# A change to a kernel

A Trainium2 kernel in raw Bass. Each change is traced through the code before it is run; then its result is given, and at the end why.

## The inputs

From the reference program:

~~~python
D_MODEL = 1024
BATCH = 1
SEQ = 256
DEPTH = 2
MEM_LEN = 256
DA_HEADS = 8
DA_HEAD_DIM = 64
DA_V_DIM = 2 * DA_HEAD_DIM
DA_WIDTH = DA_HEADS * DA_V_DIM
QK_WIDTH = DA_HEADS * 2 * DA_HEAD_DIM
LAMBDA_INIT_SCALE = 0.1
CONV_WIDTH = 512
CONV_K = 3
MEM_HEADS = 4
MEM_HEAD_DIM = 128
MEM_WIDTH = MEM_HEADS * MEM_HEAD_DIM
N_BRANCH = 3
ROPE_THETA = 10000.0
Q_BLOCK = 128
N_EXPERTS = 16
N_GROUPS = 4
EXPERTS_PER_GROUP = N_EXPERTS // N_GROUPS
TOP_K = 2
D_FF_EXPERT = 512
EXPERT_BLOCK = 128
LN_EPS = 1e-5
RMS_EPS = 1e-5
DEEPNORM_ALPHA = (2 * DEPTH) ** 0.25
DEEPNORM_BETA = (8 * DEPTH) ** -0.25
IN_SIZES = (QK_WIDTH, QK_WIDTH, DA_WIDTH, CONV_WIDTH, CONV_WIDTH, CONV_WIDTH, MEM_WIDTH, N_BRANCH * D_MODEL)
IN_COLS = sum(IN_SIZES)
IN_SPLITS = tuple(sum(IN_SIZES[:i + 1]) for i in range(len(IN_SIZES) - 1))
CTX_LEN = 256
GRID_W = 64
HEAD_DIM = 64
A_Q_HEADS = 6
A_KV_HEADS = 2
F_GROUPS = 4
F_GROUP_CH = 64
C_Q_HEADS = 6
C_KV_HEADS = 2
WINDOW = 128
NORM_EPS = 1e-6
def setup_inputs(seed=0):
    out = dict(first_inputs(seed))
    for name, value in second_inputs(seed + 1).items():
        if name != "x":
            out[name + "_2"] = value
    return out
def setup_inputs(seed=0):
    import zlib
    import numpy as np
    out = dict(_drawn_inputs(seed))
    spreads = {}
    factors = {'mem': 3.428,
     'lambda_q1': 8.0,
     'lambda_k1': 2.909,
     'lambda_q2': 6.58,
     'lambda_k2': 6.841,
     'diff_subln_g': 8.0,
     'w_mem_kv': 3.347,
     'w_br_mem': 3.481,
     'router_bias': 8.0,
     'b_ada_2': 3.621,
     'g_mix_2': 4.895,
     'q_norm_2': 8.0,
     'k_norm_2': 8.0,
     'sink_2': 8.0}
    for name, (base, spread) in spreads.items():
        noise = np.random.default_rng([zlib.crc32(name.encode()), seed]).standard_normal(out[name].shape)
        drawn = base * np.exp(spread * noise) if base else spread * noise
        out[name] = __import__('jax').numpy.asarray(drawn.astype(out[name].dtype))
    for name, factor in factors.items():
        out[name] = (out[name] * factor).astype(out[name].dtype)
    return out
~~~

## The kernel

This version passes the check below. Parts that the changes do not touch are left out, as marked.

~~~python
from contextlib import ExitStack, contextmanager
import math
import concourse.bass as bass
from concourse import mybir
ALU = mybir.AluOpType
ACT = mybir.ActivationFunctionType
F32 = mybir.dt.float32
I32 = mybir.dt.int32
AX_X = mybir.AxisListType.X
P = 128
D = 1024
DC = D // P
T = 256
TC = T // P
DEPTH = 2
HEADS = 8
MEM_HEADS = 4
# ... lines 18 to 25 stand in the diff
FF1 = 512
FF2 = 2816
FC2 = FF2 // P
FU2 = FC2 // 2
FK2 = FC2 // 2
# ... lines 31 to 40 stand in the diff
SLOTS = 64
PAIRS = EXPERTS // 2
RING = 6
# ... lines 44 to 78 left out
    def next(self, name, n=1):
        self.k[name] = self.k.get(name, 0) + n
        return self.value(name)
# ... lines 82 to 85 left out
        before = dict(self.k)
# ... lines 87 to 96 left out
def build(nc, a, out):
    ctx = ExitStack()
    with ctx:
        def sb(name, shape, dt=F32):
            return ctx.enter_context(nc.sbuf_tensor(name, shape, dt))
        def sem(name):
            return ctx.enter_context(nc.semaphore(name))
# ... lines 104 to 106 left out
        s_ctx_loaded = sem("context_loaded")
# ... lines 108 to 111 left out
        s_loaded = [sem(f"slot{i}_loaded") for i in range(RING)]
        s_free = sem("slots_free")
        s_full = {"act": sem("psum_full_for_act"), "dve": sem("psum_full_for_dve")}
# ... lines 115 to 132 left out
        s_xtok = sem("token_rows_ready")
# ... lines 134 to 139 left out
        s_logit_max = sem("logit_max_ready")
        s_logit_exp = sem("logit_exp_ready")
# ... lines 142 to 155 left out
        s_ctx = sem("context_modulated")
# ... lines 157 to 162 left out
        s_unit_read = sem("unit_products_read")
# ... lines 164 to 169 stand in the diff
        s_late_root = sem("late_root_ready")
# ... lines 171 to 183 left out
        X = sb("X", [P, DC, 2 * T])
        memT = sb("memT", [P, DC, T])
        AR = sb("arena", [P, 18432])
# ... lines 187 to 189 left out
        before = sb("before", [P, P])
# ... lines 191 to 215 left out
        tiny = sb("tiny", [P, 64])
        rounds_i = sb("rounds_i", [1, 1], I32)
        wsums = sb("wsums", [P, 2 * TC * D])
        vmem = sb("vmem", [P, TC, CONV])
        hctx = wsums[:, 0:DC * T].rearrange("p (c t) -> p c t", c=DC)
        xres = wsums[:, DC * T:DC * T + TC * D].rearrange("p (a d) -> p a d", a=TC)
        def view(start, *shape):
            n = 1
            for s in shape:
                n *= s
            v = AR[:, start:start + n]
            if len(shape) == 2:
                v = v.rearrange("p (a b) -> p a b", a=shape[0])
            elif len(shape) == 3:
                v = v.rearrange("p (a b c) -> p a b c", a=shape[0], b=shape[1])
            return v
# ... lines 232 to 239 left out
        cbT = qmT = view(6144, CC, T)
        ccT = view(7168, CC, T)
        kmT = [view(7168, CC, T), memT[:, 0:CC, :]]
        zT = view(8192, CC, T + TAPS - 1)
        oT = view(11272, HEADS, T)
        ymT = view(13320, MEM_HEADS, T)
        gates = view(9224, TC, D)
# ... lines 247 to 253 stand in the diff
        probT1 = [view(10248 + 512 * i, 4, P) for i in range(2)]
        tmp1, tmp2 = view(16392, T), view(16648, T)
        part = view(17920, 512)
        xtok = view(0, TC, D)
# ... lines 258 to 260 left out
        acc = view(8192, TC, D)
# ... lines 262 to 272 left out
        pj = view(4096, 12, 2 * T)
# ... lines 274 to 284 left out
        late_sums = view(4096, 16, P)
        late_rows = view(6144, TC, D)
        o_t1, o_t2, o_t4 = (view(4096 + KH * T * i, KH, T) for i in range(3))
        mix_rows = [view(8192 + D * i, D // T, T) for i in range(2 * TC)]
        mix_diag, down_diag = view(9224, 16, P), view(0, 16, P)
        late_g = [view(6144 + 512 * i, 512) for i in range(TC)]
        late_sig = [view(7168 + 512 * i, 512) for i in range(TC)]
        late_ff = view(8192, FC2, T)
        late_hid = [view(15360 + 512 * i, 512) for i in range(TC)]
        out_tok = view(4096, TC, D)
# ... lines 295 to 315 left out
        ff_sums = [view(13824, 12, P), wsums[:, 0:TC * D].rearrange("p (k t) -> p k t", t=P), late_sums]
# ... lines 317 to 322 left out
        bank = [banks[:, i, :] for i in range(8)]
        block = ctx.enter_context(nc.Block())
        def lncol(which, l, c, n=1):
# ... lines 326 to 331 left out
        def _(sp):
# ... lines 333 to 335 left out
            sp.sem_inc(s_free, RING)
            at = [0]
            held_by = {s: s - RING for s in range(RING)}
            def block_of(name, row):
                return a[name][ds(row, 1)].rearrange("a p n -> (a p) n")
            def tile(src, slot=None, start=0):
                s = at[0] % RING if slot is None else slot
                sp.wait_ge(s_free, RING + held_by[s] + 1)
                held_by[s] = at[0]
                at[0] += 1
# ... lines 346 to 353 stand in the diff
                        sp.wait_ge(s_params, PARAM_DMAS * 16)
                    src = block_of("w_in", l * 16 + c)
                    if l == 0 and i == 0:
                        sp.dma_start(ring[:, 0, 0:TILE // 2], src[:, 0:TILE // 2]).then_inc(s_half_tile, 16)
                        sp.dma_start(ring[:, 0, TILE // 2:TILE], src[:, TILE // 2:TILE]).then_inc(s_loaded[0], 16)
# ... lines 359 to 365 left out
                        tile(block_of("w_mem_kv", l * 2 + c))
# ... lines 367 to 369 left out
                for c in (14, 15):
                    tile(block_of("w_in", l * 16 + c))
                tile(block_of("w_br_mem", l))
                for c in (10, 11):
                    tile(block_of("w_in", l * 16 + c))
# ... lines 375 to 380 stand in the diff
                            tile(block_of(name, l * EXPERTS + pr * 2 + e))
                if l == DEPTH - 1:
                    sp.wait_ge(s_ctx, 1)
# ... lines 384 to 387 left out
                    sp.dma_start(memT[:, 4:8, :], a["dft_channels_rope"]).then_inc(s_tables2, 16)
# ... lines 389 to 391 left out
                with sp.If(more >= 1):
                    sp.wait_ge(s_free, at[0] + RING)
                    settle(sp)
                    with sp.Fori(1, T // SLOTS) as rd:
                        with sp.Fori(0, PAIRS) as pr:
                            base = (l * (T // SLOTS - 1) + rd - 1) * PAIRS + pr
                            for i, name in enumerate(("w_exp_gate", "w_exp_up", "w_exp_down")):
                                for e in range(2):
                                    src = block_of(name, l * EXPERTS + pr * 2 + e)
                                    dst = ring[:, 2 * i + e, :]
                                    sp.dma_start(dst, src).then_inc(o_loaded, 16)
                            sp.wait_ge(o_loaded, base * 96 + 96)
                            settle(sp)
                            sp.wait_ge(o_used, base + 1)
# ... lines 406 to 412 stand in the diff
            for u in range(FU2):
# ... lines 414 to 424 left out
                tile(a["w_in_2"][3 + c], late.pop(0))
# ... lines 426 to 432 left out
            for n in range(TC):
                sp.wait_ge(s_final, n + 1)
                sp.dma_start(out[P * n:P * n + P, :], view(4096 + D * n, D)).then_inc(s_out, 16)
# ... lines 436 to 492 left out
        def _(pe):
# ... lines 494 to 498 left out
            def mm(out, weights, moving, start, stop, more=False):
                ins = nc.tensor.matmul(out, weights, moving, start=start, stop=stop)
                if unsent[0] and (more or not stop):
                    ins.then_inc(s_free, unsent[0])
                    unsent[0] = 0
                return ins
# ... lines 505 to 508 left out
            def free(b):
                if b in last:
                    pe.wait_ge(*last.pop(b))
            def full(ins, b, who):
                ins.then_inc(s_full[who], 1)
                last[b] = (s_read[who], C.next("read_" + who))
# ... lines 515 to 527 left out
            def next_tile(slot=None):
                s = at[0] % RING if slot is None else slot
                at[0] += 1
                pe.wait_ge(s_loaded[s], C.next(f"loaded{s}", 16))
                return s
            def used(n=1):
                unsent[0] += n
            def slot(s, k, n):
                return ring[:, s, 0:k * n].rearrange("p (k n) -> p k n", k=k)
            def feature_product(w, chunk, src, nt, who, kc=DC, normed=False, turned=False):
                b = ring_bank(who)
                for k in range(kc):
                    if normed:
                        pe.wait_ge(s_norm, C.next("norm"))
                    if turned:
                        row_chunk(k)
                    ins = mm(bank[b][:, 0:nt], w[:, k, chunk * P:chunk * P + P], src[:, k, 0:nt],
                             start=(k == 0), stop=(k == kc - 1))
                full(ins, b, who)
# ... lines 547 to 611 left out
            def turned_merged(tc, half):
                pe.wait_ge(s_merged, C.next("merged"))
                transposes([merged[:, tc, (4 * half + j) * P:(4 * half + j + 1) * P] for j in range(4)],
                           ring_bank("act"), "act")
                return last[(turn["act"] - 1) % 2]
# ... lines 617 to 671 left out
            def gain_row(diag, bs):
                pe.wait_ge(s_late_diag, C.next("late_diag"))
                for half in range(2):
                    b = ring_bank("act") if bs == (0, 1) else bs[half]
                    free(b)
                    full(mm(bank[b][:], ones[:], diag[:, 4 * half:4 * half + 4, :], start=True, stop=True), b, "act")
# ... lines 678 to 744 left out
            def expert_pairs():
# ... lines 746 to 756 left out
                def scatter(pr):
                    pe.wait_ge(*yex_copied[pr])
                    for i in range(2 * TC):
# ... lines 760 to 762 left out
                        width = 512 if i else 256
# ... lines 764 to 779 left out
                for pr in range(PAIRS):
# ... lines 781 to 820 left out
                    used(2)
                    yex_copied.append(last[6])
                def last_scatter():
# ... lines 824 to 833 stand in the diff
                for k in range(DC):
                    ins = mm(bank[b][:, (n % 2) * T:(n % 2) * T + T], in2[n // 4][:, k, (n % 4) * P:(n % 4) * P + P],
                             hctx[:, k, :], start=(k == 0), stop=(k == DC - 1))
                if n % 2:
                    full(ins, b, "act")
            pe.wait_ge(s_consts, 1)
            pe.wait_ge(s_ones, 1)
            def turned_input(n, who):
                for c in range(0, DC, 2):
                    b = ring_bank(who)
                    for cc in range(2):
                        for tc in range(TC):
                            ins = nc.tensor.transpose(bank[b][:, cc * T + tc * P:cc * T + tc * P + P],
                                                      raw[n][:, tc, (c + cc) * P:(c + cc) * P + P], ident[:])
                    full(ins, b, who)
                return last[b]
# ... lines 850 to 875 left out
            turned_input("mem", "act")
            def turned_keys(tc):
# ... lines 878 to 888 stand in the diff
                    tile_features(X, T, "dve")
# ... lines 890 to 896 stand in the diff
                tile_features(X, T, "dve")
# ... lines 898 to 904 stand in the diff
                tile_features(X, T, "act")
                if l == 0:
                    turned_keys(1)
# ... lines 908 to 913 stand in the diff
                        free(0)
# ... lines 915 to 929 left out
                exped, copied, summed = {}, {}, None
                for s in range(len(UNITS1) + 3):
# ... lines 932 to 949 left out
                    if summed:
                        fold(summed)
                        summed = None
# ... lines 953 to 973 left out
                    if s == ADA_STEPS[-1]:
                        partial_sums(ADA_TILES - 1)
                        summed = last[0]
                pe.wait_ge(s_exp, exped[len(UNITS1) - 1])
# ... lines 978 to 990 stand in the diff
                        if tc == 0:
                            w.append(slot(next_tile(), DC, 512))
                        if tc == 0 and t == 1:
                            turned.append(turned_merged(1, 1))
                            turned.append(turned_merged(1, 0))
                        b = ring_bank("dve")
                        for k in range(DC):
                            if tc + t == 0 and k == 0:
                                pe.wait_ge(*turned[0])
                            if tc + t == 0 and k == 2:
                                turned.append(turned_merged(0, 1))
                            if tc + t == 0 and k == 4:
                                pe.wait_ge(*turned[1])
                            if tc and t + k == 0:
                                pe.wait_ge(*turned[3])
# ... lines 1006 to 1011 left out
                def logits(tc):
                    at_ = EXPERTS * tc
                    mm(bank[4][:, at_:at_ + EXPERTS], ones[0:1, :], rbias[0:1, :], start=True, stop=False)
                    for i, k in enumerate(NORM_ORDER):
                        norm_chunk(k)
# ... lines 1017 to 1035 stand in the diff
                mm(bank[5][:, 16:32], ones[:], onehot[0][:, 0, :], start=True, stop=False)
                full(mm(bank[5][:, 16:32], before[:], onehot[0][:, 1, :], start=False, stop=True), 5, "dve")
# ... lines 1038 to 1043 stand in the diff
                with pe.If(more < 1):
                    last_scatter()
# ... lines 1046 to 1061 left out
                settle(pe)
                def normed_rows_turned():
# ... lines 1064 to 1082 stand in the diff
                ll, hl, hh, lh = weights
                t1, t2, t4 = sums
# ... lines 1085 to 1101 left out
                product(0, x_[:, lo, :], ll, lo_ready).then_inc(s_full["act"], 1)
# ... lines 1103 to 1127 left out
            def mix_units(out_of, fourier_out):
                def heads(k):
# ... lines 1130 to 1133 left out
                def other_heads(k):
                    if k == 1:
                        pe.wait_ge(*out_of[1])
                for u in range(2):
                    w = slot(next_tile(3 + u), DC, 512)
                    quarters = (w[:, 0:KH, 0:T], w[:, KH:DC, 0:T], w[:, KH:DC, T:2 * T], w[:, 0:KH, T:2 * T])
                    row_unit(quarters, h2, (o_t1, o_t2, o_t4), KH, lo_ready=heads if u == 0 else None,
                             hi_ready=other_heads if u == 0 else None,
# ... lines 1142 to 1201 left out
            def hidden_turned(u, tc):
                pe.wait_ge(s_late_hid, 2 * u + tc + 1)
                free(7)
                for j in range(LATE_UNITS[u][2]):
                    ins = nc.tensor.transpose(bank[7][:, j * P:j * P + P], late_hid[tc][:, j * P:j * P + P], ident[:])
                ins.then_inc(s_full["act"], 1)
                last[7] = (s_late_ff, 2 * u + tc + 1)
            def late_unit(src, sums, wa, wb, kh, width, summed, begins=True, ends=True,
                          lo_ready=None, hi_ready=None, after_first=None, after_second=None, after_third=None):
# ... lines 1211 to 1238 left out
                pe.wait_ge(s_row_sums, summed)
# ... lines 1240 to 1252 left out
            def late_tail(out_of, fourier_out):
                rows = h2[:, :, 0:T]
                def heads(k):
# ... lines 1256 to 1259 left out
                def other_heads(k):
# ... lines 1261 to 1267 stand in the diff
                    s = next_tile(late.pop(0))
                    wa = ring[:, s, 0:DC * width].rearrange("p (k n) -> p k n", k=DC)
                    if width == 512:
                        wb = slot(next_tile(late.pop(0)), DC, 512)
# ... lines 1272 to 1292 stand in the diff
                release()
            late = list(LATE_SLOTS)
            for l in range(DEPTH):
# ... lines 1296 to 1300 left out
                for t in range(3):
                    w = slot(next_tile(late.pop(0)), DC, 512) if l else in2[t]
                    for c in range(4):
# ... lines 1304 to 1307 left out
                        feature_product(w, c, h2, proj_tokens(l, n) if l else T, "act", normed=(n + l == 0),
                                        turned=(l > 0 and n in (0, 3)))
# ... lines 1310 to 1416 left out
        def _(act):
# ... lines 1418 to 1446 left out
            def done(ins):
                ins.then_inc(s_read["act"], 1)
            def copy_chunk(dst, n=T, func=ACT.Copy, scale=1.0):
                done(fn(dst, take()[:, 0:n], func, scale=scale))
# ... lines 1451 to 1456 left out
            def table_of(func):
                act.drain()
                fn(tiny[:, 60:61], ones[:, 0:1], func)
            def row_norm(src, t0, t1):
                act.wait_ge(s_var, C.next("var"))
                fn(rstd[:, t0:t1].unsqueeze(2), moments[:, t0:t1, 1:2], ACT.Sqrt, bias=ln_eps[:]).then_inc(s_sqrt, 1)
                act.wait_ge(s_moments, C.next("moments"))
                for tc in range(t0, t1):
                    fn(src[:, tc, 0:512], src[:, tc, 0:512], ACT.Identity, scale=rstd[:, tc:tc + 1],
                       bias=nbias[:, tc:tc + 1]).then_inc(s_rows_a, 1)
            def turned_rows(which, l, tc, b=6):
                act.wait_ge(s_full["act"], C.next("full_act"))
                for c in range(DC // 2):
                    fn(X[:, c, tc * P:tc * P + P], bank[b][:, c * P:c * P + P], ACT.Identity,
                       scale=lncol(which, l, c), bias=lncol(which + 1, l, c)).then_inc(s_norm, 1)
# ... lines 1472 to 1476 left out
            def first_product():
                act.wait_ge(s_full["act"], C.next("full_act"))
                n = C.next("unit", 6)
                if n > 6:
                    act.wait_ge(s_unit_read, n - 10)
                nc.scalar.copy(unit_first, bank[0][:]).then_inc(s_first, 1)
# ... lines 1483 to 1504 left out
            def expert_pairs():
# ... lines 1506 to 1510 left out
                for pr in range(PAIRS):
# ... lines 1512 to 1518 left out
                    act.wait_ge(s_full["act"], C.next("full_act"))
# ... lines 1520 to 1522 left out
                    for nh in range(2):
                        act.wait_ge(s_full["act"], C.next("full_act"))
# ... lines 1525 to 1528 left out
            for c, b in enumerate(FIRST_BANKS):
                act.wait_ge(s_full["act"], C.next("full_act"))
                done(nc.scalar.copy(cbT[:, c, :], bank[b][:, 0:T]))
            act.wait_ge(s_angle, 1)
            fn(cosT[:], ang[:, 1, :], ACT.Sin).then_inc(s_angle, 1)
            fn(sinT[:], ang[:, 0, :], ACT.Sin).then_inc(s_angle, 1)
# ... lines 1535 to 1541 left out
            fn(lamsum, lamsum, ACT.Exp).then_inc(s_lam_exp, 1)
            fn(tiny[:, 16:32], tiny[:, 0:16], ACT.Sigmoid).then_inc(s_lam_exp, 1)
            def keys_copied(l, tc):
# ... lines 1545 to 1554 stand in the diff
                        fn(hctx[:, c, :], hctx[:, c, :], ACT.Identity, scale=gmod[:, c, 1:2], bias=ada[:, 0, c, 1:2])
                    act.drain().then_inc(s_ctx, 1)
# ... lines 1557 to 1574 left out
                for s in range(len(UNITS1) + 2):
                    if 0 <= s - 2:
                        what, _, n = UNITS1[s - 2]
                        n = 4 if what == "mem" else n
                        act.wait_ge(s_full["act"], C.next("full_act"))
# ... lines 1580 to 1587 left out
                    if s == ADA_STEPS[-1]:
                        act.wait_ge(s_full["act"], C.next("full_act"))
                        done(nc.scalar.copy(part, bank[0][:]))
                act.wait_ge(s_heads, C.next("heads"))
                heads = [(view(2048 + 512 * i, 512), oT[:, 2 * i:2 * i + 2, :].rearrange("p a t -> p (a t)"))
# ... lines 1593 to 1604 left out
                if l == 0:
                    act.dma_start(raw["ctx_2"], a["ctx_2"].rearrange("(c p) d -> p c d", p=P)).then_inc(s_ctx_loaded, 16)
# ... lines 1607 to 1609 left out
                for tc in range(TC):
                    row_norm(xres, tc, tc + 1)
                    turned_rows(0, l, tc)
                table_of(ACT.Exp)
# ... lines 1614 to 1627 stand in the diff
                more = act.value_load(rounds_i[0:1, 0:1])
                with act.If(more < 1):
                    act.drain().then_inc(s_sig, PAIRS * N_OVER)
                    act.sem_inc(s_read["act"], OVER_INC["read_act"] * N_OVER)
                    act.sem_inc(s_full["act"], OVER_INC["full_act"] * N_OVER)
# ... lines 1633 to 1636 left out
                            expert_pair(pr)
                if l == DEPTH - 1:
# ... lines 1639 to 1649 stand in the diff
            def modulate(nt, shift):
# ... lines 1651 to 1657 left out
            def row_first_copied(w=512):
                act.wait_ge(s_full["act"], C.next("full_act"))
                act.wait_ge(s_unit_read, C.next("unit", 6) - 10)
                nc.scalar.copy(first_p[:, 0:w], bank[0][:, 0:w]).then_inc(s_first, 1)
            def rows_normed(j, rows):
# ... lines 1663 to 1666 left out
                fn(rstd[:].unsqueeze(2), moments[:, :, 0:1], ACT.Sqrt, scale=1.0 / D,
                   bias=tiny[:, 62:63]).then_inc(s_late_root, 1)
# ... lines 1669 to 1672 left out
            def row_chunks(j, banks_, l, shift):
                for tc in range(TC):
                    act.wait_ge(s_full["act"], C.next("full_act"))
# ... lines 1676 to 1716 left out
            def late_tail():
# ... lines 1718 to 1727 left out
                def turned(tc):
# ... lines 1729 to 1732 left out
                def hidden_turned(u):
                    _, c0, n = LATE_UNITS[u]
                    for tc in range(TC):
                        act.wait_ge(s_full["act"], C.next("full_act"))
                        nc.scalar.copy(late_ff[:, c0:c0 + n, tc * P:tc * P + P],
                                       bank[7][:, 0:n * P].rearrange("p (k t) -> p k t", k=n)).then_inc(s_late_ff, 1)
# ... lines 1739 to 1749 left out
                for u, (width, _, _) in enumerate(LATE_UNITS):
# ... lines 1751 to 1753 left out
                    for tc in range(TC):
                        act.wait_ge(s_late_gate, C.next("late_gate"))
                        fn(late_sig[tc][:, 0:width], late_g[tc][:, 0:width], ACT.Sigmoid).then_inc(s_sig, 1)
# ... lines 1757 to 1761 left out
            def context_copy(i):
                act.wait_ge(s_full["act"], C.next("full_act"))
                src = bank[CTX_BANKS[i]][:].rearrange("p (c t) -> p c t", c=2)
                n = 2 * i
                if n == 4:
                    nc.scalar.copy(pj[:, 4, T:2 * T], src[:, 0, :])
                    ins = fn(pj[:, 5, T:2 * T], src[:, 1, :], ACT.Copy, scale=0.125)
                else:
                    ins = fn(pj[:, n:n + 2, T:2 * T], src, ACT.Copy, scale=0.125 if n == 6 else 1.0)
                done(ins)
            act.drain()
            act.wait_ge(s_norm_v, 2 * DEPTH * DC)
            squares2(h2, T)
# ... lines 1775 to 1784 stand in the diff
                    copy_chunk(pj[:, n, 0:m], m, scale=0.125 if n in (5, 6, 7) else 1.0)
                def turned_values(kind):
                    copy_chunk(vt2[:, kind, :, :].rearrange("p a b -> p (a b)"), 512)
# ... lines 1788 to 1792 left out
                for n in range(4):
                    m = proj_tokens(l, n)
                    fn(squares_h[:, n, 0:m], pj[:, n, 0:m], ACT.Square).then_inc(s_square, 1)
# ... lines 1796 to 1841 left out
        def _(dve):
# ... lines 1843 to 1851 left out
            def filled():
                dve.wait_ge(s_full["dve"], C.next("full_dve"))
            def done(ins):
                ins.then_inc(s_read["dve"], 1)
# ... lines 1856 to 1868 left out
            def row_sum(src, sums, i, kh=KH):
                lo, hi, first, second = slice(0, kh), slice(kh, 2 * kh), slice(0, P), slice(P, T)
                part_ = lambda i: sums[:, kh * i:kh * i + kh, :]
                a, b, op = ((src[:, lo, second], src[:, hi, second], ALU.add), (part_(0), src[:, lo, first], ALU.subtract),
                            (src[:, lo, first], src[:, lo, second], ALU.subtract),
                            (src[:, hi, first], part_(1), ALU.subtract))[i]
                drain()
                tt(part_(i), a, b, op)
                if i == 3:
                    drain().then_inc(s_row_sums, 1)
# ... lines 1879 to 1937 left out
            def turned_rows(which, l, tc, b=7):
                filled()
                for c in range(DC // 2, DC):
                    tsc(X[:, c, tc * P:tc * P + P], bank[b][:, (c - 4) * P:(c - 3) * P], lncol(which, l, c),
                        lncol(which + 1, l, c), ALU.mult, ALU.add).then_inc(s_norm_v, 1)
# ... lines 1943 to 2023 left out
            def conditions():
# ... lines 2025 to 2033 left out
                    v.tensor_copy(qk_norm[:, 1, l:l + 1], vecC[:, 44 + l:45 + l])
# ... lines 2035 to 2041 stand in the diff
                        drain().then_inc(s_keys, 1)
                unit(UNIT_SLOTS[l][3], lambda tc, half: (key_rows, vmem)[half][:, tc, :], each=key_row,
                     second_filled=second_filled)
            for l in range(DEPTH):
                for dst, scale in ((qT, 0.125), (kT, 1.0)):
                    for h in range(HEADS):
# ... lines 2048 to 2055 left out
                        if l == DEPTH - 1 and dst is kT:
                            tt(hctx[:, h, :], X[:, h, T:2 * T], part[:, 0:T], ALU.mult).then_inc(s_scaled, 1)
# ... lines 2058 to 2095 left out
                for s in range(len(UNITS1) + 3):
                    if s < len(UNITS1):
# ... lines 2098 to 2100 left out
                        if what == "diff":
                            c0 = n * P - P
# ... lines 2103 to 2231 left out
                dve.wait_ge(s_logit_exp, C.next("logit_exp"))
# ... lines 2233 to 2255 left out
                v.tensor_copy(rounds_i[:], tiny[0:1, 57:58])
                drain().then_inc(s_rounds, 1)
# ... lines 2258 to 2265 stand in the diff
                with dve.If(more < 1):
# ... lines 2267 to 2271 left out
                with dve.Else():
# ... lines 2273 to 2279 left out
                            expert_pair()
# ... lines 2281 to 2293 stand in the diff
                    if scale0 is not None:
# ... lines 2295 to 2297 left out
                for c in range(DC):
                    if scale0 is not None:
                        tt(h2[:, c, 0:nt], X[:, c, 0:nt], root2[:, 0:nt], ALU.mult).then_inc(s_scaled, 1)
# ... lines 2301 to 2310 stand in the diff
                tt(sums[1], a11, a21, ALU.subtract)
# ... lines 2312 to 2397 left out
            def mix_units():
# ... lines 2399 to 2416 left out
                rows_normed(1, mix_rows)
# ... lines 2418 to 2424 stand in the diff
                    needed = [(s_, 16 * counts[s_]) for s_ in places[2:]]
                    weights = []
                    for s_ in places:
                        start = down_late if s_ == 5 else 0
                        weights.append(ring[:, s_, start:start + FK2 * T].rearrange("p (k n) -> p k n", k=FK2))
                    def loaded():
                        for s_, n in needed:
                            dve.wait_ge(s_loaded[s_], n)
# ... lines 2433 to 2435 left out
                    row_unit(u, weights, gain_rows, loaded=loaded, x_done=u, c_done=u,
                             gains_ready=(None, None) if u else (lambda: dve.wait_ge(s_gain_rows, 1),
                                                                lambda: dve.wait_ge(s_gain_rows, 2)),
                             filler=None if u else (lambda: modulation(1, 4, 8)), x_normed=x_normed if u else None)
                rows_normed(1, down_rows)
                row_chunks(1, CTX_TURN_BANKS, 1, 0)
            def seven_products():
# ... lines 2443 to 2446 left out
                dve.wait_ge(s_free, RING + before2)
# ... lines 2448 to 2753 left out
    heads = np.zeros((P, 1, 2 * P))
# ... lines 2755 to 2765 left out
TILED = {"w_in": 512, "w_mem_kv": 512, "w_br_attn": 512, "w_br_conv": D, "w_br_mem": D, "w_out": 512, "w_ada_2": 512,
# ... lines 2767 to 2771 left out
        for k0, n0 in ((0, 0), (FK2, 0), (FK2, T), (0, T)):
# ... lines 2773 to 2776 left out
    width = TILED[name]
# ... lines 2778 to 2783 left out
    rows = k // P
# ... lines 2785 to 2795 left out
    for width, c, _ in LATE_UNITS:
# ... lines 2797 to 2800 left out
    rows = down.reshape(FC2, P, D).transpose(1, 0, 2)
    tiles = []
    for c0, kh in DOWN_BLOCKS:
# ... lines 2804 to 2827 left out
~~~

## The check

Each version is built for the chip and then run in the instruction-level simulator with its race detector on. The run must end, and the outputs must be finite and agree with the reference within bounds. A version can fail by a data race, a semaphore race, a deadlock, NaN or inf, wrong values, a read of memory that it has not written, or a refusal by the build. The simulator fills memory that was never written with NaN and refuses most reads of bytes that still belong to an earlier tile.

## Change 1, to the kernel above

~~~diff
--- before.py
+++ after.py
@@ -18,8 +18,10 @@
 CONV = 512
 CC = CONV // P
 TAPS = 3
-UNIT_AT = ((6, 9, 11, 12, 27, 30, 32), (6, 11, 13, 0, 27, 30, 32))
-ROWS_SUMMED = 5
+UNIT_AT = ((6, 9, 11, 12, 27, 30, 32), (5, 10, 12, None, 26, 29, 31))
+TILES1 = (85, 84)
+ROWS_SUMMED = (0, 5)
+ROWS_SUMMED1 = 9
 FIRST_TILES = ((6, 7, 0, 1, 2, 3, 4, 5, 8, 12, 13), (0, 1, 2, 3, 4, 5, 6, 7, 8, 12, 13))
 EXPERTS = 16
 PER_GROUP = 4
@@ -31,10 +33,11 @@
 KH = DC // 2
 DOWN_PLACES = ((2, 0, 1, 5), (2, 1, 5, 0))
 X_BANKS, CTX_TURN_BANKS = ((7, 0), (3, 2)), ((7, 6), (3, 2))
+FILL_BANKS = (3, 2)
 FIRST_BANKS = (0, 1, 4, 5)
 LN2_BANKS = ((7, 6), (4, 5))
 LOAD_PAIR = 3
-UNIT_SLOTS = [[(84 * l + i) % 6 for i in UNIT_AT[l]] for l in range(DEPTH)]
+UNIT_SLOTS = [[i if i is None else (TILES1[0] * l + i) % 6 for i in UNIT_AT[l]] for l in range(DEPTH)]
 LATE_SLOTS = [(2, 0, 1, 3, 4, 5)[i % 6] for i in range(3 + 2 + FU2 + 6)]
 LATE_UNITS = tuple((512, 4 * u, 4) for u in range(FU2 // 2)) + ((256, 4 * (FU2 // 2), 2),)
 DOWN_BLOCKS = ((0, 3), (6, 4), (14, 4))
@@ -164,6 +167,7 @@
         s_row_sums = sem("row_sums_ready")
         s_tile_sums = sem("tile_sums_ready")
         s_keys = sem("memory_key_rows_ready")
+        s_kmem = sem("second_memory_keys_in_place")
         s_late_diag = sem("late_gate_diagonals_ready")
         s_late_gain = sem("late_final_gain_loaded")
         s_late_rows = sem("late_rows_summed")
@@ -247,7 +251,9 @@
         merged = view(14344, TC, D)
         mergedT = view(0, DC, T)
         conv_sums, key_rows = view(7168, 8, P), view(13320, TC, CONV)
-        mem_sums = [view(11272, 16, P), wsums[:, TC * D:2 * TC * D].rearrange("p (k t) -> p k t", t=P)]
+        mem_sums = view(11272, 16, P)
+        keys_next = wsums[:, TC * D:TC * D + CC * T].rearrange("p (c t) -> p c t", c=CC)
+        early_ctx = view(16896, 4, T)
         x_sums1, x_sums2, o_sums = (view(at_, 16, P) for at_ in (11272, 4096, 6144))
         unit_first, unit_two, unit_three, unit_done = (view(at_, 512) for at_ in (16904, 16392, 17416, 4096))
         probs1 = [view(9224 + 512 * i, 2, 2 * P) for i in range(2)]
@@ -346,8 +352,7 @@
                 sp.dma_start(ring[:, s, start:start + src.shape[1]], src).then_inc(s_loaded[s], 16)
             for l in range(DEPTH):
                 if l:
-                    for c in (0, 1):
-                        tile(block_of("w_mem_kv", l * 2 + c))
+                    tile(block_of("w_mem_kv", l * 2))
                 for i, c in enumerate(FIRST_TILES[l]):
                     if l == 0 and i == 2:
                         sp.dma_start(raw["mem"], a["mem"].rearrange("(c p) d -> p c d", p=P)).then_inc(s_inputs, 16)
@@ -375,6 +380,7 @@
                 for name in ("w_br_attn", "w_out"):
                     for c in (0, 1):
                         tile(block_of(name, l * 2 + c))
+                tile(a["w_in_2"][0] if l == DEPTH - 1 else block_of("w_mem_kv", (l + 1) * 2 + 1))
                 for pr in range(PAIRS):
                     for name in ("w_exp_gate", "w_exp_up", "w_exp_down"):
                         for e in range(2):
@@ -406,7 +412,7 @@
                             settle(sp)
                 with sp.Else():
                     sp.sem_inc(o_loaded, 96 * PAIRS * (T // SLOTS - 1))
-            for c in range(3):
+            for c in (1, 2, 0):
                 tile(a["w_in_2"][c], c)
             for c in range(2):
                 tile(a["w_out_2"][c], 3 + c)
@@ -824,10 +830,10 @@
                     scatter(PAIRS - 1)
                     pe.wait_ge(*last.pop(0))
                 return more, last_scatter
-            in2 = []
+            in2 = [slot(c, DC, 512) for c in range(3)]
             def context_chunk(n):
                 if n % 4 == 0:
-                    in2.append(slot(next_tile(), DC, 512))
+                    next_tile(n // 4)
                 b = CTX_BANKS[n // 2]
                 if n % 2 == 0:
                     free(b)
@@ -878,11 +884,9 @@
                 pe.wait_ge(s_keys, C.next("keys"))
                 transposes([key_rows[:, tc, h * P:h * P + P] for h in range(MEM_HEADS)], ring_bank("act"), "act")
             def memory_unit(l, summed, between=None):
-                unit(memT, mem_sums[l], summed=summed, between=between, last_but_one=lambda: turned_keys(0))
+                unit(memT, mem_sums, summed=summed, between=between, last_but_one=lambda: turned_keys(0))
             for l in range(DEPTH):
                 tile_features(X, T, "dve", fresh=(l > 0))
-                if l:
-                    turned_keys(1)
                 if l == DEPTH - 1:
                     norm_sums([hctx[:, c, :] for c in range(DC)], T, mean_d, 5, s_square)
                 for t in range(3):
@@ -890,7 +894,7 @@
                 if l:
                     for tc in range(TC):
                         token_rows(tc)
-                unit(X, x_sums1, summed=ROWS_SUMMED * l + 1 + l)
+                unit(X, x_sums1, summed=ROWS_SUMMED[l] + 1)
                 if l:
                     tile_features(X, T, "act")
                     tile_features(X, T, "act")
@@ -898,7 +902,7 @@
                 unit(X, x_sums1)
                 release()
                 pe.wait_ge(s_conv, C.next("conv"))
-                unit(cbT, conv_sums, summed=ROWS_SUMMED * l + 2 + l, kh=CC // 2,
+                unit(cbT, conv_sums, summed=ROWS_SUMMED[l] + 2, kh=CC // 2,
                      width=512 if l else 256)
                 if l == 0:
                     memory_unit(l, 3)
@@ -908,6 +912,8 @@
                 all_read()
                 pe.wait_ge(s_cond, 1)
                 pe.wait_ge(s_unit_read, C.value("unit_read"))
+                if l:
+                    pe.wait_ge(s_kmem, 1)
                 def partial_sums(t):
                     w = slot(next_tile(), DC, 512)
                     if t == 0:
@@ -978,13 +984,13 @@
                 def head_sums():
                     for hp in range(HEADS // 2):
                         norm_sums([view(2048 + 512 * hp, 512)], 512, mean_d, 4 + hp % 2, s_square)
-                unit(X, x_sums2, summed=ROWS_SUMMED * l + 4, between=head_sums)
+                unit(X, x_sums2, summed=ROWS_SUMMED[l] + 4 - l, between=head_sums)
                 token_blocks(ymT)
                 unit(X, x_sums2)
                 release()
                 pe.wait_ge(s_attn_out, C.next("attn_out"))
                 turned = []
-                unit(oT, o_sums, summed=ROWS_SUMMED * l + 5, last_but_one=lambda: turned.append(turned_merged(0, 0)))
+                unit(oT, o_sums, summed=ROWS_SUMMED[l] + 5 - l, last_but_one=lambda: turned.append(turned_merged(0, 0)))
                 w = []
                 for tc in range(TC):
                     for t in range(2):
@@ -1017,19 +1023,33 @@
                         ins = mm(bank[4][:, at_:at_ + EXPERTS], X[:, k, tc * P:tc * P + P], wr[:, k, :],
                                  start=False, stop=(i == DC - 1))
                     return ins
+                if l == DEPTH - 1:
+                    pe.wait_ge(s_ctx, 1)
+                w_fill = slot(next_tile(), DC, 512)
+                def filler(f, k0, k1):
+                    b = FILL_BANKS[f]
+                    if k0 == 0:
+                        free(b)
+                    if l < DEPTH - 1:
+                        for k in range(k0, k1):
+                            ins = mm(bank[b][:], memT[:, k, f * P:f * P + P], w_fill[:, k, :],
+                                     start=(k == 0), stop=(k == DC - 1))
+                    else:
+                        for i in range(2 * k0, 2 * k1):
+                            c, k = divmod(i, DC)
+                            ins = mm(bank[b][:, c * T:c * T + T], w_fill[:, k, (2 * f + c) * P:(2 * f + c) * P + P],
+                                     hctx[:, k, :], start=(k == 0), stop=(k == DC - 1))
+                    if k1 == DC:
+                        full(ins, b, "act")
                 free(4)
+                filler(0, 0, 4)
+                turned_rows(xres, 1)
                 logits(0)
-                turned_rows(xres, 1)
+                full(logits(1), 4, "dve")
                 token_rows(0)
-                full(logits(1), 4, "dve")
                 token_rows(1)
                 xtok_copied = (s_read["act"], C.value("read_act"))
-                if l == 0:
-                    pe.wait_ge(s_ctx_loaded, 16)
-                    turned_input("ctx_2", "act")
-                else:
-                    for j in range(2):
-                        gain_row(mix_diag[:, 8 * j:8 * j + 8, :], (0, 1))
+                filler(0, 4, DC)
                 pe.wait_ge(s_chosen, C.next("chosen"))
                 free(5)
                 mm(bank[5][:, 0:16], before[:], onehot[0][:, 0, :], start=True, stop=True)
@@ -1038,6 +1058,14 @@
                 free(6)
                 mm(bank[6][:, 0:16], ones[:], onehot[0][:, 0, :], start=True, stop=False)
                 full(mm(bank[6][:, 0:16], ones[:], onehot[0][:, 1, :], start=False, stop=True), 6, "dve")
+                if l == 0:
+                    pe.wait_ge(s_ctx_loaded, 16)
+                    turned_input("ctx_2", "act")
+                else:
+                    for j in range(2):
+                        gain_row(mix_diag[:, 8 * j:8 * j + 8, :], (0, 1))
+                filler(1, 0, DC)
+                used()
                 pe.wait_ge(*xtok_copied)
                 more, last_scatter = expert_pairs()
                 begun = (dict(C.k), dict(last), unsent[0])
@@ -1064,19 +1092,24 @@
                     for tc in range(TC):
                         turned_rows(acc, tc, LN2_BANKS[tc])
                 if l == DEPTH - 1:
-                    pe.wait_ge(s_ctx, 1)
-                    context_chunk(0)
-                    context_chunk(2)
+                    context_chunk(4)
+                    context_chunk(6)
                     normed_rows_turned()
                 else:
-                    memory_unit(l + 1, 1 + ROWS_SUMMED * (l + 1), normed_rows_turned)
-            for n in (1, 3):
+                    w = slot(next_tile(), DC, 512)
+                    for c in range(MEM_HEADS):
+                        if c == 2:
+                            normed_rows_turned()
+                        feature_product(w, c, memT, T, "act")
+                    used()
+            for n in (5, 7):
                 context_chunk(n)
             C.next("norm", DC)
             for c in range(DC):
                 square_step(h2, c, T, 4)
-            for n in range(4, 12):
+            for n in range(8, 12):
                 context_chunk(n)
+            next_tile(0)
             pe.wait_ge(s_tables2, 64)
             def row_unit(weights, tokens, sums, kh, lo_ready=None, hi_ready=None, sums_ready=None, each_used=None,
                          after_second=None, after_fourth=None, after_fifth=None):
@@ -1261,7 +1294,7 @@
                     if k == 1:
                         pe.wait_ge(*out_of[1])
                 wa, wb = (slot(next_tile(late.pop(0)), DC, 512) for half in range(2))
-                late_unit(rows, late_sums, wa, wb, KH, 512, ROWS_SUMMED * DEPTH + 1, lo_ready=heads, hi_ready=other_heads)
+                late_unit(rows, late_sums, wa, wb, KH, 512, ROWS_SUMMED1 + 1, lo_ready=heads, hi_ready=other_heads)
                 used(2)
                 rows_turned(row_parts(late_rows[:, 0, :]), (7, 6))
                 for u, (width, c0, nc_) in enumerate(LATE_UNITS):
@@ -1272,21 +1305,21 @@
                     else:
                         wb = ring[:, s, DC * width:2 * DC * width].rearrange("p (k n) -> p k n", k=DC)
                     if u == 0:
-                        late_unit(rows, late_sums, wa, wb, KH, width, ROWS_SUMMED * DEPTH + 2,
+                        late_unit(rows, late_sums, wa, wb, KH, width, ROWS_SUMMED1 + 2,
                                   lo_ready=row_chunk, hi_ready=lambda k: row_chunk(KH + k),
                                   after_second=lambda: rows_turned(row_parts(late_rows[:, 1, :]), (7, 6)))
                     elif width == 512:
-                        late_unit(rows, late_sums, wa, wb, KH, width, ROWS_SUMMED * DEPTH + 2, after_first=lambda: hidden_turned(u - 1, 0),
+                        late_unit(rows, late_sums, wa, wb, KH, width, ROWS_SUMMED1 + 2, after_first=lambda: hidden_turned(u - 1, 0),
                                   after_second=lambda: hidden_turned(u - 1, 1))
                     else:
-                        late_unit(rows, late_sums, wa, wb, KH, width, ROWS_SUMMED * DEPTH + 2, after_second=lambda: hidden_turned(u - 1, 0),
+                        late_unit(rows, late_sums, wa, wb, KH, width, ROWS_SUMMED1 + 2, after_second=lambda: hidden_turned(u - 1, 0),
                                   after_third=lambda: hidden_turned(u - 1, 1))
                     used(2 if width == 512 else 1)
                 u = len(LATE_UNITS) - 1
                 for b, (c0, kh) in enumerate(DOWN_BLOCKS):
                     wa, wb = (slot(next_tile(late.pop(0)), 2 * kh, 512) for half in range(2))
                     pe.wait_ge(s_late_ff, (4, 8, 12)[b])
-                    late_unit(late_ff[:, c0:c0 + 2 * kh, :], ff_sums[b], wa, wb, kh, 512, ROWS_SUMMED * DEPTH + 3 + b, begins=(b == 0),
+                    late_unit(late_ff[:, c0:c0 + 2 * kh, :], ff_sums[b], wa, wb, kh, 512, ROWS_SUMMED1 + 3 + b, begins=(b == 0),
                               ends=(b == 2), after_first=(lambda: hidden_turned(u, 0)) if b == 0 else None,
                               after_second=(lambda: hidden_turned(u, 1)) if b == 0 else None)
                     used(2)
@@ -1545,10 +1578,8 @@
                 done(nc.scalar.copy(kmT[l][:, :, tc * P:tc * P + P], take()[:].rearrange("p (h t) -> p h t", h=MEM_HEADS)))
             for l in range(DEPTH):
                 if l == DEPTH - 1:
-                    keys_copied(l, 0)
                     for c in range(DC):
                         fn(hctx[:, c, :], X[:, c, T:2 * T], ACT.Square).then_inc(s_square, 1)
-                    keys_copied(l, 1)
                     root(part[:, 0:T])
                     for c in range(DC):
                         act.wait_ge(s_scaled, C.next("scaled"))
@@ -1614,14 +1645,20 @@
                 for i in range(2 * TC):
                     copy_chunk(xtok[:, i // 2, 512 * (i % 2):512 * (i % 2) + 512], 512)
                 act.drain().then_inc(s_xtok, 1)
+                def filler_copied(f):
+                    act.wait_ge(s_full["act"], C.next("full_act"))
+                    dst = early_ctx[:, 2 * f:2 * f + 2, :].rearrange("p a t -> p (a t)") if l else vmem[:, f, :]
+                    done(nc.scalar.copy(dst, bank[FILL_BANKS[f]][:]))
+                filler_copied(0)
+                act.wait_ge(s_logit_max, C.next("logit_max"))
+                fn(tiny[:, 34:36], tiny[:, 34:36], ACT.Exp).then_inc(s_logit_exp, 1)
+                table_of(ACT.Sigmoid)
                 if l == 0:
                     input_turned(X, T)
                 else:
                     for i in range(2 * 2):
                         copy_chunk(gain_rows[i // 2][:, 512 * (i % 2):512 * (i % 2) + 512], 512)
-                act.wait_ge(s_logit_max, C.next("logit_max"))
-                fn(tiny[:, 34:36], tiny[:, 34:36], ACT.Exp).then_inc(s_logit_exp, 1)
-                table_of(ACT.Sigmoid)
+                filler_copied(1)
                 expert_pairs()
                 act.wait_ge(s_rounds, C.next("rounds"))
                 settle(act)
@@ -1639,11 +1676,17 @@
                     act.dma_start(ln_gain, a["ln2_g"][l, :].partition_broadcast(P)).then_inc(s_ln_rows, 16)
                     act.dma_start(ln_bias, a["ln2_b"][l, :].partition_broadcast(P)).then_inc(s_ln_rows, 16)
                 table_of(ACT.Sqrt)
+                row_norm(acc, 0, TC)
                 if l < DEPTH - 1:
-                    first_product()
-                row_norm(acc, 0, TC)
+                    for c in range(2):
+                        copy_chunk(keys_next[:, c, :])
                 for tc in range(TC):
                     turned_rows(2, l, tc, LN2_BANKS[tc][1])
+                if l < DEPTH - 1:
+                    for c in range(2, MEM_HEADS):
+                        copy_chunk(keys_next[:, c, :])
+                    act.drain()
+                    nc.scalar.copy(kmT[l + 1], keys_next).then_inc(s_kmem, 1)
             def squares2(dst, nt):
                 for c in range(DC):
                     fn(dst[:, c, 0:nt], X[:, c, 0:nt], ACT.Square).then_inc(s_square, 1)
@@ -1775,10 +1818,11 @@
             for l in range(DEPTH):
                 nt = tokens2(l)
                 if l == 0:
-                    context_copy(0)
-                    context_copy(1)
+                    context_copy(2)
+                    context_copy(3)
                     modulate(T, lambda c, j: ada[:, 0, c, j:j + 1])
-                    for i in range(2, 6):
+                    nc.scalar.copy(pj[:, 0:4, T:2 * T], early_ctx)
+                    for i in range(4, 6):
                         context_copy(i)
                 def raw_copy(n):
                     m = proj_tokens(l, n) if l else T
@@ -2035,7 +2079,7 @@
                 drain().then_inc(s_cond, 1)
             def memory_summed(l):
                 for i in range(4):
-                    row_sum(memT, mem_sums[l], i)
+                    row_sum(memT, mem_sums, i)
             def memory_unit(l, second_filled=False):
                 def key_row(tc, half, c):
                     if half == 0:
@@ -2258,8 +2302,6 @@
                 dve.wait_ge(s_xtok, C.next("xtok"))
                 tsc(acc, xtok, ALPHA, None, ALU.mult)
                 drain()
-                if l < DEPTH - 1:
-                    memory_summed(l + 1)
                 expert_pairs()
                 more = dve.value_load(rounds_i[0:1, 0:1])
                 begun = dict(C.k)
@@ -2281,13 +2323,9 @@
                     for i in range(2 * TC):
                         row_stats(acc, i // 2, i % 2)
                 row_norm(acc, 0, TC)
-                if l < DEPTH - 1:
-                    filled()
                 for tc in range(TC):
                     turned_rows(2, l, tc, LN2_BANKS[tc][0])
                 C.next("norm", 2 * DC)
-                if l < DEPTH - 1:
-                    memory_unit(l + 1, second_filled=True)
             dve.wait_ge(s_tables2, 64)
             def rms(nt, which, l, scale0, b=0):
                 for c in range(DC):
@@ -2301,10 +2339,11 @@
                     else:
                         stt(h2[:, c, 0:nt], X[:, c, 0:nt], lncol(which, 0, c), root2[:, 0:nt], ALU.mult, ALU.mult) \
                             .then_inc(s_norm, 1)
-            before2 = DEPTH * 84
+            before2 = sum(TILES1)
+            loads = lambda s_: (before2 - s_ + RING - 1) // RING
             def held(u):
                 s_ = u % 3
-                dve.wait_ge(s_loaded[s_], 16 * (before2 // RING + 1 + u // 3 + 1))
+                dve.wait_ge(s_loaded[s_], 16 * (loads(s_) + 1 + u // 3 + 1))
                 return ring[:, s_, :].rearrange("p (k n) -> p k n", k=DC)
             def sums_but_last(w, sums):
                 a11, a21, a22 = w[:, 0:KH, 0:2 * P], w[:, 0:KH, 2 * P:4 * P], w[:, KH:DC, 2 * P:4 * P]
@@ -2418,7 +2457,7 @@
                 filled()
                 row_chunks(1, CTX_TURN_BANKS, 0, 24)
             def down_units():
-                counts = {s_: before2 // RING + 1 + (FU2 + 2 - s_) // 3 if s_ < 3 else before2 // RING for s_ in (0, 1, 2, 5)}
+                counts = {s_: loads(s_) + 1 + (FU2 + 2 - s_) // 3 if s_ < 3 else loads(s_) for s_ in (0, 1, 2, 5)}
                 for u, places in enumerate(DOWN_PLACES):
                     for s_ in places:
                         counts[s_] += 1
~~~

### Trace

1. Hunks in order.
- Constants: `UNIT_AT[1]` shifts by one, with None for memory. `TILES1=(85, 84)`, `ROWS_SUMMED` becomes a pair, and `FILL_BANKS=(3, 2)` and `UNIT_SLOTS` change.
- New semaphore `s_kmem`. `mem_sums` becomes a single view. New views are `keys_next` (wsums 2048..3072) and `early_ctx` (arena 16896..17920).
- Sync queue: layer 1 starts with one `w_mem_kv` tile. One filler tile is added before the pairs. `w_in_2` goes to slots 1, 2, 0.
- PE: `context_chunk` uses fixed slots. The layer-1 memory unit is removed and `s_kmem` is waited. `filler` is added, `turned_rows(xres, 1)` moves ahead of `logits(0)`, and `turned_input("ctx_2")`/`gain_row` move behind the rank products. Keys become a plain feature product. Context chunks 0..3 are dropped.
- ACT: `filler_copied` is added, and the logit Exp moves ahead of the ctx and gain copies. Keys go through `keys_next`. `early_ctx` is copied into `pj`.
- DVE: the layer-1 memory sums and unit are removed, and `loads(s_)` replaces `before2 // RING`.

2. Tile counts. Layer 0 had 84 tiles and gains the filler, giving 85. Layer 1 loses one at the front and gains one, giving 84. The total is 169, indices 0..168. `loads(0)=(169+5)//6=29`, `loads(1)=173//6=28`, `loads(2)=172//6=28`, `loads(5)=169//6=28`. Index 168 sits in slot 0, so slot 0 does have 29 loads. Layer-1 units: 6, 11, 13, 27, 30, 32 each move down by one because one front tile is gone, and the slot is `(85 + i) % 6`. These agree.

3. Do the explicit slots release in the right order? Tiles 169, 170, 171 go to slots 1, 2, 0. PE takes slot 1 at chunk 4, slot 2 at chunk 8, then `next_tile(0)`. `used` counts only a number, and the projections use in2[0] first, so the first release could stand for slot 1. By `held(u)`, the next loads into these slots go to slots `u % 3`, beginning with slot 0. That load waits for index 171, meaning all three releases, and the sync queue issues in order. Slots 1 and 2 follow it, so there is no early overwrite.

4. Row-sum counts. Layer 0 gives 1, 2, 3, 4, 5. Layer 1 without memory gives 6, 7, 8, 9, and the code asks for 5+1, 5+2, 5+4-1, 5+5-1. The late units ask for 9+1 onward. PE, ACT and DVE each lose one unit (`memory_unit`, `first_product`, DVE `memory_unit`), so the `unit` counters keep step. `turned_keys(1)` in layer 1 goes together with both `keys_copied` calls.

5. Keys and values. The filler at layer 0 computes mem rows × `w_mem_kv[3]` into `vmem[:, f, :]`, 512 columns in one bank. The key tile `w_mem_kv[2]` gives four feature products. ACT copies two, does `turned_rows`, copies two more, then drains and copies `keys_next` to `kmT[1]`, which is memT chunks 0..3. Are memT's readers finished by then? The last product's `full` covers every earlier PE read of memT, since matmuls complete in order. PE waits `s_kmem` before attention. `keys_next` lies over `xres`, whose printed readers on PE finished before the experts. Closed on the printed lines.

6. Order of "act" fulls around the router. PE issues turned_rows(1), four token rows, filler 0, then four ctx or gain fulls, then filler 1. ACT takes turned_rows, four `xtok` copies, `filler_copied(0)`, the logit Exp, four ctx or gain copies, `filler_copied(1)`. The sequences match. PE's `s_chosen` wait does not need the Exp, and the Exp needs only filler 0 and the logits, both issued earlier. No cycle.

7. Banks. `filler(f, ...)` calls `free(b)` at k0 = 0, and `full` leaves a `last` entry for the next user. Group 0 in bank 3 is split around work in other printed banks (4) and in the "act" ring (0, 1 by `last[(turn["act"] - 1) % 2]`). Nothing printed clears its bits midway.

8. `turned_rows(xres, 1)` now precedes `logits(0)`. ACT's `turned_rows` reads bank 6 and increments only `s_norm`, and DVE's reads bank 7 and increments `s_norm_v`. Before the change, the `norm_chunk` waits inside `logits(0)` also covered the evacuation of banks 6 and 7 for tc = 0. Whether PE's `turned_rows` frees its banks itself stands in left-out lines, so this stays open.

9. The move of `gain_row` in layer 1 changes when `mix_diag` is read. `mix_diag = view(9224, 16, P)` spans arena 9224..11272. `mix_diag[:, 0:8, :]` is 9224..10248. `acc = view(8192, TC, D)` spans 8192..10240. The overlap is 9224..10240, 1016 columns on every partition. DVE writes it at `dve.wait_ge(s_xtok, ...)`, `tsc(acc, xtok, ALPHA, None, ALU.mult)`. What orders that write after PE's reads?

10. The old chain: PE `gain_row` → full "act" → ACT's four `copy_chunk(gain_rows...)` → ACT logit Exp, `s_logit_exp` → `dve.wait_ge(s_logit_exp, ...)` → rounds → `acc`. The Exp stood behind the gain copies on ACT's in-order queue, and that carried the order.

11. The new chain: ACT does the `xtok` copies, increments `s_xtok`, copies filler 0 and runs the Exp, all before the gain copies. DVE passes `s_logit_exp` and, ahead of that, signals `s_chosen`. PE then issues bank 5 and bank 6 rank products with `full(..., 5, "dve")` and `full(..., 6, "dve")`, and only afterwards `gain_row(mix_diag[:, 0:8, :], (0, 1))`. DVE reads those two banks, writes `rounds_i`, drains, waits `s_xtok` (already given) and writes `acc`. The bank 6 full precedes the `gain_row` matmuls, so it says nothing about them. `s_late_diag` runs from ACT to PE, not from PE to DVE. `s_read["act"]` of the gain copies is not waited on by any printed DVE line before `acc`. PE's own `pe.wait_ge(*xtok_copied)` holds back only the experts.

12. Could a left-out wait close it? Lines 2233 to 2255 lie between `s_logit_exp` and the `rounds_i` copy and cannot be read. The rank reads need PE fulls issued ahead of `gain_row`. The old order needed no further wait, and no hunk adds one on DVE. PE reading the diagonal while DVE overwrites it is therefore unordered, two engines on the same SBUF bytes.

13. The same hoist applies in layer 0 to `raw["ctx_2"]`, which PE now reads after `s_chosen`. Its address is left out, so overlap with `acc` cannot be decided.

14. `early_ctx`, 16896..17920, ends exactly where `part` begins, within 18432. It is written by ACT and read by ACT into `pj[:, 0:4, T:2 * T]`. Whether expert scratch crosses it is left out. Chunks 5, 6, 7 carried the scale 0.125 and none of 0..3 did, so the plain copy matches. `hctx` is guarded by `pe.wait_ge(s_ctx, 1)`.

15. Weighing: counters, slots and arithmetic close. The unordered pair is PE's `gain_row` read of `mix_diag` against DVE's write of `acc` in layer 1, whose only printed ordering was removed by moving the Exp forward. It is met during the run, ahead of any comparison of values. The possible bank 6/7 hazard of step 8 would be the same kind. The forecast is a report from the race detector. The remaining doubt is an unseen DVE wait.

Verdict before the run: it fails with a data race (chance of passing: 20 in 100).

### Result

The version failed with a data race.

~~~text
RaceCondition: Single-core race (core 0)
WRITE(arena) without proper synchronization with prior op READ(arena) which is PE instruction #2312, but this WRITE is only synchronized with PE instructions through #2311.
Prior Instruction I-4042 :  PE Matmult wait:S[psum_read_by_act]>=277 out=[dt.float32@banks_set:[[4096, 128], [1, 512]]] in=[dt.float32@arena_set+9224:[[18432, 128], [1, 512]], dt.float32@ones_set:[[128, 128], [1, 128]]] start_tensor_calc=True stop_tensor_calc=True tile_size=(128, 128) tile_position=(0, 0)  update:S[psum_full_for_act]++1
Current Instruction I-11738 : DVE TensorScalarPtr wait:S[token_rows_ready]>=2 out=[dt.float32@arena_set+8192:[[18432, 128], [1, 2048]]] in=[dt.float32@arena_set:[[18432, 128], [1, 2048]], 1.4142135623730951] op0=AluOpType.mult reverse0=False op1=AluOpType.bypass reverse1=False apply_transpose=False is_tensor_scalar_addr=False is_scalar_tensor_tensor=False is_tensor_tensor_scan=False negate_second_output=False 
~~~

## Trying a fix

Steps 9 to 11 found this. PE instruction #2312 is the first `gain_row` matmul, reading arena 9224 to 9736. The DVE write is `tsc(acc, xtok, ALPHA, None, ALU.mult)`, arena 8192 to 10240, behind `token_rows_ready` >= 2. It needs an order after those reads, and `s_xtok` can carry it.

~~~diff
--- before.py
+++ after.py
@@ -1645,5 +1645,4 @@
                 for i in range(2 * TC):
                     copy_chunk(xtok[:, i // 2, 512 * (i % 2):512 * (i % 2) + 512], 512)
-                act.drain().then_inc(s_xtok, 1)
                 def filler_copied(f):
                     act.wait_ge(s_full["act"], C.next("full_act"))
@@ -1659,4 +1658,5 @@
                     for i in range(2 * 2):
                         copy_chunk(gain_rows[i // 2][:, 512 * (i % 2):512 * (i % 2) + 512], 512)
+                act.drain().then_inc(s_xtok, 1)
                 filler_copied(1)
                 expert_pairs()
~~~

Each gain copy waits for its PE full, so `s_xtok` now follows all four diagonal reads, and in layer 0 the `ctx_2` transposes. The count stays one per layer. The Exp stays early, and PE reaches `gain_row` without needing `acc`, so no printed cycle arises. An unseen earlier waiter on `s_xtok` could deadlock. Hidden faults may remain around banks 6 and 7, `early_ctx` in the expert phase, or the slot counts. A pass is somewhat more likely than not. Chance of passing: 66 in 100.

The patched version passed the check.

The patched version passes, so in the check the added order closes the reported pair and none of the feared deadlock, bank, `early_ctx` or slot faults shows; it was not run on a chip. The patch cures the fault. It orders more than the fault needs: DVE's `acc` write now also waits for all four gain copies, and in layer 0 for the `ctx_2` copies. The Exp stays early. Placing `gain_row` before the rank products would likely serve too, untested.

## Why change 1 failed

The rule is that a write must be ordered after every earlier read of its bytes, and across engines a semaphore chain has to carry that order. It comes from the message, and the Trainium skill's architecture page agrees: engines synchronise only through semaphores, and unsynced access to one memory is a real hazard. Before the change the logit Exp stood behind the gain copies on ACT's queue, so `s_logit_exp` carried that order to DVE. The `gain_row` matmuls also stood ahead of the bank 5 and bank 6 rank products on PE, so the "dve" fulls of those products carried it a second time, provided that DVE's left-out lines wait for them before `acc`. The change took both away: it moved the Exp ahead of the gain copies, and `gain_row` behind the rank products. A chip could read overwritten gains; whether timing would hide it is not run.

The trace in hindsight. The forecast was right. Steps 9 to 11 decided it, and the missing order that they found holds. The message confirms the pair and the missing order, and its two ranges bear out the shared columns; the old chain and the place of the bank 6 `full` are read from the code. Step 15 goes wrong where it says that the only printed ordering was removed by moving the Exp forward. In the old PE order the rank products' "dve" fulls also followed the `gain_row` reads, so moving `gain_row` mattered as well. The verdict does not change.

Step 12 rested partly on left-out DVE lines; the message settles that no wait there orders the pair. Step 8 (`turned_rows` and banks 6 and 7) also rested on left-out lines. The patched version leaves that order unchanged and passes, so the checker finds no fault in it. Step 13 (`raw["ctx_2"]` against `acc`) is settled for the failing version too: the report comes at the layer-1 `acc` write, so layer 0's reads and write had both run without one. Neither was claimed as a second fault. Steps 5 and 14 leaned on unprinted uses of their memory, and the pass covers them for the checker.

To carry over. When instructions change places on one in-order queue, list what each later semaphore increment proved to other engines about the work ahead of it, and look for an access on another engine that relied on that. Here moving the Exp removed one such order between the `mix_diag` reads and the overlapping `acc` write, and moving `gain_row` removed the other.
